# A change to a kernel

A Trainium2 kernel in raw Bass. Each change is traced through the code before it is run; then its result is given, and at the end why.

## The inputs

From the reference program:

~~~python
D_MODEL = 1024
BATCH = 1
SEQ = 512
DEPTH = 2
DEC_BATCH = 8
DEC_SEQ = 4
PAST_LEN = 512
PAGE_SIZE = 128
N_MIXERS = 2
N_ATTN_LAYERS = (DEPTH + 1) // 2
N_REC_LAYERS = DEPTH // 2
N_HEADS = 16
HEAD_DIM = D_MODEL // N_HEADS
KV_GROUPS = 2
HEADS_PER_GROUP = N_HEADS // KV_GROUPS
CMP_BLOCK = 32
CMP_STRIDE = 16
CMP_HIDDEN = 256
SEL_BLOCK = 64
SEL_TOPK = 16
WINDOW = 512
Q_BLOCK = 64
NSA_Q_COLS = N_HEADS * HEAD_DIM
NSA_KV_COLS = 6 * KV_GROUPS * HEAD_DIM
NSA_IN_COLS = NSA_Q_COLS + NSA_KV_COLS + 3 * N_HEADS
ATTN_SCALE = HEAD_DIM ** -0.5
FORCE_SCORE = 1e6
NEG_INF = -1e30
D_RNN = D_MODEL
RG_BLOCKS = 4
RG_BLOCK_DIM = D_RNN // RG_BLOCKS
RG_CONV = 4
RG_C = 8.0
D_FF = 3 * D_MODEL
FFN_CONV = 3
D_PLE = 256
ALPHA = (2 * DEPTH) ** 0.25
BETA = (8 * DEPTH) ** -0.25
LN_EPS = 1e-5
kernel_name = 'nsa_rglru_convffn_hybrid_step'
~~~

The reference program's inputs, by name, type and shape:

~~~text
x_prompt: float32 [1, 512, 1024]
x_sample: float32 [8, 4, 1024]
cache_nsa_kv: float32 [1, 40, 128, 4, 2, 64]
cache_nsa_win: float32 [1, 8, 512, 2, 2, 64]
state_rglru_h: float32 [1, 8, 1024]
state_rglru_conv: float32 [1, 8, 3, 1024]
state_ffn_conv: float32 [2, 8, 2, 6144]
page_table: int32 [8, 4]
p_prompt: float32 [2, 1, 512, 256]
p_sample: float32 [2, 8, 4, 256]
nsa_w_in: float32 [1, 1024, 1840]
nsa_w_out: float32 [1, 1024, 1024]
nsa_cmp_pe: float32 [1, 2, 32, 64]
nsa_cmp_w1: float32 [1, 2, 32, 64, 256]
nsa_cmp_b1: float32 [1, 2, 256]
nsa_cmp_w2: float32 [1, 2, 256, 64]
rg_w_in: float32 [1, 1024, 2048]
rg_conv_w: float32 [1, 4, 1024]
rg_conv_b: float32 [1, 1024]
rg_gate_a_w: float32 [1, 4, 256, 256]
rg_gate_a_b: float32 [1, 1024]
rg_gate_x_w: float32 [1, 4, 256, 256]
rg_gate_x_b: float32 [1, 1024]
rg_lambda: float32 [1, 1024]
rg_w_out: float32 [1, 1024, 1024]
ffn_w_up: float32 [2, 1024, 6144]
ffn_conv_w: float32 [2, 3, 6144]
ffn_conv_b: float32 [2, 6144]
ffn_w_down: float32 [2, 3072, 1024]
ln_mix_g: float32 [2, 1024]
ln_mix_b: float32 [2, 1024]
ln_ffn_g: float32 [2, 1024]
ln_ffn_b: float32 [2, 1024]
ple_w_proj: float32 [2, 256, 1024]
ple_w_gate: float32 [2, 1024, 1024]
~~~

## The kernel

This version passes the check below. Parts that the changes do not touch are left out, as marked.

~~~python
from contextlib import ExitStack
import numpy as np
import concourse.bass as bass
from concourse import mybir
F32 = mybir.dt.float32
F32R = mybir.dt.float32r
BF16 = mybir.dt.bfloat16
I32 = mybir.dt.int32
ALU = mybir.AluOpType
ACT = mybir.ActivationFunctionType
AX_X = mybir.AxisListType.X
P = 128
D = 1024
KT = D // P
SEQ = 512
NB, NS = 8, 4
HALF = 272
HP = 256
TOK = 2 * HALF
# ... lines 20 to 22 left out
NJ = 8
PAGES = 4
NC = 31
SCALE = HD ** -0.5
NEG = -1e30
ALPHA = 4 ** 0.25
EPS = 1e-5
FT = 24
THIRD = 8
CH = KT * P
OPW = 4624
# ... lines 34 to 42 stand in the diff
    taker, pair, bank, last_user = [], [], [], []
    piece, load_after, slot_of, turn_of, load_order = [], [], [], [], []
    turns, slot_freed = [0] * 4, [None] * 4
    where, piece_at = {}, {}
# ... lines 47 to 53 left out
    def new_piece(kind, at):
        piece.append((kind, at))
# ... lines 56 to 60 left out
    def item(who, p, its_banks, pieces):
        o = len(taker)
        taker.append(who)
        pair.append(p)
        bank.append(its_banks)
        for c in pieces:
            last_user[c] = o
        return o
    def plain(name, tiles, takers, chunks_of, pair_of=None):
# ... lines 70 to 72 left out
        for _ in range(n_chunks):
# ... lines 74 to 78 left out
        for n in range(tiles):
            p = pair_of(n) if pair_of else len(taker) % 2
            item(takers(n), p, (2 * p, 2 * p + 1), [base + c for c in chunks_of(n)])
    def crossed(name):
        first_piece[name], first_item[name] = len(piece), len(taker)
        for d in range(2):
            slots = (2, 3, next_slot(), next_slot())
            c = [chunk(slot) for slot in slots]
            if d == 0:
                load_order[-2:-2] = c[0:2]
                load_order.extend(c[2:4])
# ... lines 90 to 108 stand in the diff
    plain("w_out", 8, lambda n: "dve", one)
    for layer in (0, 1):
        if layer == 1:
# ... lines 112 to 117 left out
        for t in range(3):
            plain(f"up{layer}{t}", 16, lambda n: "act", one, lambda n: (1, 0, 2, 3)[n % 4])
            if t in CROSSED:
# ... lines 121 to 127 left out
    before = [sorted({x for b in bank[o] for x in [max((x for x in range(o) if b in bank[x]), default=None)] if x is not None})
              for o in range(len(bank))]
# ... lines 130 to 132 left out
 SLOT_OF, TURN_OF, WHERE, PIECE_AT) = plan()
N_CHUNKS, N_PIECES = len(SLOT_OF), len(PIECE)
RAWS, SLOTS, AHEAD = 2, 4, 3
def taken(o):
    return TAKER[o], sum(1 for t in TAKER[:o + 1] if t == TAKER[o])
# ... lines 138 to 150 left out
def build(nc, a, outs):
    ctx = ExitStack()
    with ctx:
        def sb(name, cols, dt=F32, parts=P):
            return ctx.enter_context(nc.sbuf_tensor(name, [parts, cols], dt))
        def sem(name):
            return ctx.enter_context(nc.semaphore(name))
# ... lines 158 to 160 left out
        HI, LO = sb("HI", SLOTS * CH, F32R), sb("LO", SLOTS * CH, F32R)
# ... lines 162 to 164 left out
        GL_AT = X_AT - 4 * OPW
        GH_AT = GL_AT - 4 * OPW
# ... lines 167 to 188 left out
        (CACHE, VM, KS, QS, KC, GT, GS, _, KT4, KR, XPR, VH_), at = carve(0, sizes)
        (_, W2, HPR, AT, _, GTC, _, HS), _ = carve(at, [128, 256, 128, 578, 30, TOK, 0, 1024])
# ... lines 191 to 199 left out
        (PB,), _ = carve(at, [2048])
# ... lines 201 to 213 left out
        LATER = [nc.alloc_sbuf_tensor_at(f"LATER{e}", [P, 96], F32, offset=GH_AT - 4 * 256 + 384 * e)[:, :] for e in range(2)]
# ... lines 215 to 219 left out
        (PP, SQ, RS, LT), at_ln = carve(0, [KT * TOK, 2 * TOK, TOK, 2 * TOK])
        at_taps = NA - (9 * U + 3 * HALF + 48 * 34)
        (EXT, CV, G1, PR_EVEN, ST, CS), _ = carve(at_taps, [4 * U, 4 * U, U, 3 * HALF, 48 * 16, 48 * 18])
        (MP, _, DELTA, PRAW), _ = carve(at_ln, [TOK, TOK, TOK, 2 * TOK])
        XS2 = over("XS2", ARENA_AT, at_ln + TOK, TOK)
        BLOCK, TRIO = 4 * P, 3 * HALF
        (TF, PR_ODD, SUMS, MORE), at_end = carve(4 * TRIO, [4 * TRIO, TOK, 2 * BLOCK, 2 * CH])
# ... lines 227 to 235 stand in the diff
        (REC, RR, VV, REXT, RCV, RTM, LAST), _ = carve(0, [KT * TOK, KT * TOK, KT * TOK, 2 * UR, UR, 2 * TOK, 8 * 36])
        GB = nc.alloc_sbuf_tensor_at("GB", [P, KT * TOK], F32, offset=GL_AT)[:, :]
        def t3(ap, n=KT):
            return ap.rearrange("p (k t) -> p k t", k=n)
        X3, PP3, REC3, RR3, VV3, GB3 = t3(X[:, :]), t3(PP), t3(REC), t3(RR), t3(VV), t3(GB)
        XH3, XL3 = t3(XH[:, 0:KT * TOK]), t3(XL[:, 0:KT * TOK])
        GH3, GL3 = t3(GH[:, 0:KT * TOK]), t3(GL[:, 0:KT * TOK])
        OPERANDS = ((XH, XL, XH3, XL3), (GH, GL, GH3, GL3))
# ... lines 244 to 254 left out
        def product_halves(p):
            if p % 2:
                return halves(PR_ODD)
            return PR_EVEN.rearrange("p (s t) -> p s t", s=3)[:, 0:3:2, :]
        def banks(o):
            b = 2 * PAIR[o]
            return PS[:, b:b + 2, 0:HALF]
# ... lines 262 to 268 stand in the diff
        act_chain, dve_chain, pool_chain = sem("act_chain"), sem("dve_chain"), sem("pool_chain")
        phase_end = sem("phase_end")
        x_back = sem("x_back")
# ... lines 272 to 296 left out
        delta_ready, x_biased = sem("delta_ready"), sem("x_biased")
# ... lines 298 to 302 left out
        prod_done = sem("prod_done")
# ... lines 304 to 313 left out
        PROD0 = (2, 2 + 24 + 8 + 2)
# ... lines 315 to 396 left out
            def did(self, ins):
                self.n += 1
                ins.then_inc(self.s, 1)
            def sync(self):
                self.eng.wait_ge(self.s, self.n)
        def wait_taken(eng, o):
            who, n = taken(o)
            eng.wait_ge(act_took if who == "act" else dve_took, n)
        def up_item(layer, m):
            return O0[f"up{layer}{m // 16}"] + m % 16
        def down_item(layer, t, n):
            return O0[f"down{layer}{t}"] + n
        def product_item(layer, t, d, step, q):
            return WHERE[f"down{layer}{t}", d, step, q]
        def product_piece(layer, t, d, step, q):
            return PIECE_AT[f"down{layer}{t}", d, step, q]
        def product_bank(o):
# ... lines 414 to 423 stand in the diff
            return FIRST_BLOCK[n]
        def at_phase(eng, n):
            eng.wait_ge(phase_end, 3 * n)
            if n == 1:
                eng.wait_ge(tr_done, 2)
            elif n == 2:
                eng.wait_ge(ot_done, 2)
            elif n == 3:
                eng.wait_ge(tile_done, O0["rec"])
        def landed(eng, c):
            eng.wait_ge(raw_landed[SLOT_OF[c]], 16 * TURN_OF[c])
        def nth(c):
            return sum(1 for kind, _ in PIECE[:c + 1] if kind == PIECE[c][0])
        def split_source(c):
            kind, at = PIECE[c]
            return SUMS if kind == "sums" else RAW_HOME[SLOT_OF[at]]
        def split_hi(act, c):
            kind, at = PIECE[c]
# ... lines 442 to 444 left out
            elif kind == "main":
                act.wait_ge(s4_summed, nth(c))
            elif kind == "sums":
                act.wait_ge(s1_summed, 2 * nth(c))
            else:
                act.wait_ge(s3_summed, nth(c))
            if c >= SLOTS:
                act.wait_ge(tile_done, LAST_USER[c - SLOTS] + 1)
            nc.scalar.activation(HI[:, s * CH:(s + 1) * CH], split_source(c), ACT.Copy).then_inc(hi_ready, 1)
        def split_lo(dve, c):
            s = c % SLOTS
            dve.wait_ge(hi_ready, c + 1)
            nc.vector.tensor_tensor(LO[:, s * CH:(s + 1) * CH], split_source(c),
                                    HI[:, s * CH:(s + 1) * CH].bitcast(F32), ALU.subtract).then_inc(lo_ready, 1)
        class Splits:
            def __init__(self, eng, fn):
                self.eng, self.fn, self.c, self.cap = eng, fn, 0, N_PIECES
            def after(self, o, more=0):
                self.upto(min((USED_UP[o] if o >= 0 else 0) + AHEAD + more, self.cap))
            def upto(self, c):
                while self.c < c:
                    if self.c < N_PIECES:
                        self.fn(self.eng, self.c)
                    self.c += 1
        block = ctx.enter_context(nc.Block())
        @block.sync
        def _(sp):
            W = a["w_stream"]
            def load(c):
                sp.dma_start(RAW_HOME[SLOT_OF[c]], W[c * P:(c + 1) * P, :]).then_inc(raw_landed[SLOT_OF[c]], 16)
# ... lines 475 to 479 left out
            for c in LOAD_ORDER[RAWS:]:
                if LOAD_AFTER[c] is not None:
                    sp.wait_ge(lo_ready, LOAD_AFTER[c] + 1)
# ... lines 483 to 506 left out
        def _(pool):
# ... lines 508 to 555 left out
            pool.wait_ge(act_took, 7)
            gsc = a["gate_scratch"]
            with nc.allow_non_contiguous_dma(reason="48 gates per sampled token, 4 bytes each"):
                for h in range(2):
                    for bs in range(4 * NS):
                        rows = gsc[h].rearrange("(b j s) r -> b s j r", b=4, j=NJ)[bs // NS, bs % NS]
                        pool.dma_start(rows, GTC[0:48, h * HALF + HP + bs:h * HALF + HP + bs + 1]).then_inc(gate_dma, 16)
# ... lines 563 to 594 left out
            def tail(layer, ph):
# ... lines 596 to 599 left out
                def first_tap(t, n):
# ... lines 601 to 610 left out
                    pool.wait_ge(prod_done, 8 * t + (PROD0[layer] + n // 2 - 1))
                    g.tensor_copy(CS[:, 144 * t + 18 * f:144 * t + 18 * f + 2], e[:, SEQ:SEQ + 2]).then_inc(pool_chain, 1)
                    g.tensor_copy(CS[:, 144 * t + 18 * f + 2:144 * t + 18 * f + 18].rearrange("p (b c) -> p b c", b=NB),
# ... lines 614 to 693 stand in the diff
                chain.n += 2 * 48
                chain.sync()
                pool.dma_start(outs["ffn_conv"][layer], CS[:, :]).then_inc(out_dma, 16)
# ... lines 697 to 708 left out
        def _(act):
# ... lines 710 to 737 left out
            for n in range(15):
                act.wait_ge(tile_done, n + 1)
# ... lines 740 to 749 left out
                elif n == 6:
                    s.activation(halves(GTC[0:48, :]), o[0:48, :, :], ACT.Sigmoid).then_inc(act_took, 1)
                else:
# ... lines 753 to 755 left out
                    chain.did(s.activation(QF[:, j, :].rearrange("p (h t) -> p h t", h=2), o[:, :, 0:HP], ACT.Copy,
                                           scale=SCALE))
# ... lines 758 to 773 left out
            def q_hi(at):
                for j in range(at, at + 4, 2):
                    for gg in range(2):
                        rows = slice(64 * gg, 64 * gg + 64)
# ... lines 778 to 888 left out
            def sample_exps(v):
                u = 64 + v
                nm, _, sm, _ = maxima(v)
# ... lines 892 to 929 left out
            def centred(idx, o0, layer=None):
                def part(k):
                    if k < FUSED:
                        act.wait_ge(d_ready, FUSED * idx + k + 1)
                    else:
                        act.wait_ge(dve_took, taken(o0 + k)[1])
                    if layer is not None:
                        s.activation(with_params(OPERANDS[1 - layer][0])[:, k, :, 0:HALF], halves(X3[:, k, :]), ACT.Copy,
                                     scale=par(f"ln_mg{layer}", k)).then_inc(dg_hi, 1)
                    s.activation(SQ8[k], X3[:, k, :], ACT.Square).then_inc(sq_ready, 1)
                for k in range(KT):
                    if k == 7:
                        part(7)
                    act.wait_ge(tile_done, o0 + k + 1)
                    splits.after(o0 + k)
                    if k == 2:
                        act.wait_ge(shift_done, idx + 1)
                        s.activation(halves(MP), PS[:, 4:6, 0:HALF], ACT.Copy, scale=4.0).then_inc(shift_took, 1)
# ... lines 948 to 954 left out
            def root(idx):
                act.wait_ge(v_ready, idx + 1)
                s.activation(RS, LT[:, 0:TOK], ACT.Abs_reciprocal_sqrt).then_inc(r0_ready, 1)
# ... lines 958 to 960 left out
            def tail(layer):
                if layer == 0:
                    s.activation(SMALL[:, 508:509], SMALL[:, 1:2], ACT.Copy).then_inc(mid_hi, 1)
                ah, _, ah3, _ = OPERANDS[layer]
                _, _, bh3, _ = OPERANDS[1 - layer]
                up0 = up_item(layer, 0)
                nb = 48 * layer
                def tap_source(m):
# ... lines 969 to 971 left out
                    act.wait_ge(tile_done, o + 1)
# ... lines 973 to 980 left out
                    s.activation(es[:, :, :, 2:6], src[:, :, HP:HALF].rearrange("p h (b s) -> p h b s", b=4),
                                 ACT.Identity, bias=bias).then_inc(act_took, 1)
                def gelu(p):
                    n = 2 * (p % 8)
                    act.wait_ge(ext_free, EXT0[layer] + 2 * p + 1)
                    act.wait_ge(prod_done, PROD0[layer] + p)
                    s.activation(G1[:, 0:UO], CV[:, (n % 4) * U:(n % 4) * U + UO], ACT.Gelu_apprx_tanh).then_inc(gelu_done, 1)
                def product_hi(p):
                    act.wait_ge(prod_done, PROD0[layer] + p + 1)
                    if p // 8 in CROSSED and p % 2 == 0:
                        act.wait_ge(t1_sum, 4 * crossed_before(layer, p // 8) + p % 8 // 2 + 1)
                        s.activation(bh3[:, p % 8, :], PR_EVEN[:, 0:TOK], ACT.Copy).then_inc(mid_hi, 1)
                    else:
                        s.activation(halves(bh3[:, p % 8, :]), product_halves(p), ACT.Copy).then_inc(mid_hi, 1)
                def operand_hi(t, j):
# ... lines 996 to 1006 stand in the diff
                splits.after(up0)
                tap_source(0)
# ... lines 1009 to 1020 left out
                for t in range(3):
                    for n in range(16):
# ... lines 1023 to 1025 left out
                        if t == 0 and n < 9:
                            act.wait_ge(tile_done, o + 1)
# ... lines 1028 to 1032 left out
                        if t == 0:
                            if n == 6:
                                gelu(1)
                                product_hi(1)
                            else:
                                if n in highs:
                                    product_hi(highs[n])
# ... lines 1040 to 1042 left out
                            if n >= 12:
                                for k in (2 * n - 24, 2 * n - 23):
                                    act.wait_ge(in_lo, IN_COUNT[f"ln1_{layer}"] + k + 1)
                                    s.activation(X3[:, k, :], X3[:, k, :], ACT.Identity, bias=par(f"ln_mb{layer}", k)).then_inc(x_biased, 1)
                        elif n == 15:
                            pass
                        elif n % 2:
# ... lines 1050 to 1070 stand in the diff
                idx = 2 * layer + 1
                centred(idx, down_item(layer, 2, 0))
                def proj(k):
                    o = O0[f"proj{layer}"] + k
                    act.wait_ge(tile_done, o + 1)
# ... lines 1076 to 1079 left out
                    s.activation(halves(PP3[:, k, :]), banks(o), ACT.Copy).then_inc(act_took, 1)
# ... lines 1081 to 1095 left out
                for k in range(KT):
                    o = O0[f"gate{layer}"] + k
                    if layer == 1 and k == 7:
                        act.wait_ge(y_ready, 14)
                        act.wait_ge(last_half, 1)
                        s.activation(LT[:, TOK:TOK + HALF], banks(o)[:, 0, :], ACT.Sigmoid).then_inc(last_gate, 1)
                        act.wait_ge(tile_done, o + 1)
                        s.activation(LT[:, TOK + HALF:2 * TOK], banks(o)[:, 1, :], ACT.Sigmoid).then_inc(act_took, 1)
                        continue
                    act.wait_ge(tile_done, o + 1)
                    if k >= 2:
                        act.wait_ge(y_ready, 8 * layer + k - 1)
                    s.activation(halves(LT[:, (k % 2) * TOK:(k % 2 + 1) * TOK]), banks(o), ACT.Sigmoid)\
                        .then_inc(act_took, 1)
                    splits.after(o)
                    if layer == 0:
                        act.wait_ge(y_ready, k + 1)
                        s.activation(XH3[:, k, :], X3[:, k, :], ACT.Copy).then_inc(in_hi, 1)
                        if k == 3:
                            act.wait_ge(lam_ready, 1)
                            s.activation(SMALL[:, 40:48], SMALL[:, 40:48], ACT.Exp, scale=-1.0).then_inc(sp_ready, 1)
# ... lines 1117 to 1119 left out
            for n in range(8):
                o = O0["rec"] + n
                act.wait_ge(tile_done, o + 1)
# ... lines 1123 to 1201 left out
        def _(dve):
# ... lines 1203 to 1251 left out
            def q_lo(at):
                for j in range(at, at + 4, 2):
                    for gg in range(2):
                        dve.wait_ge(q_split, j + gg + 1)
                        rows, other = slice(64 * gg, 64 * gg + 64), slice(64 - 64 * gg, 128 - 64 * gg)
# ... lines 1257 to 1279 left out
            for n in range(8):
# ... lines 1281 to 1283 left out
                if n % 2:
# ... lines 1285 to 1288 left out
                    rows = lambda ap: ap.rearrange("p (r c) -> p r c", c=32)
# ... lines 1290 to 1305 left out
                if n == 3:
                    q_lo(0)
                    dve.wait_ge(w2_took, 1)
                    for gg in range(2):
                        rows = slice(64 * gg, 64 * gg + 64)
# ... lines 1311 to 1321 left out
                if n == 5:
                    dve.wait_ge(qk_hi, 4)
                    for gg in range(2):
                        rows = slice(64 * gg, 64 * gg + 64)
# ... lines 1326 to 1430 left out
            def sample_max(x):
                u = 64 + x
                nm, nm2, _, _ = maxima(x)
# ... lines 1434 to 1458 left out
            def sample_scales(x):
                _, _, sums, sc = maxima(x)
# ... lines 1461 to 1468 left out
            def sample_sum(x):
                hb, gg = x // 2, x % 2
                _, _, _, sc = maxima(x)
# ... lines 1472 to 1518 left out
            def residual(o, k, scale):
                dve.wait_ge(tile_done, o + 1)
                dve.wait_ge(dve_took, taken(o)[1] - 1)
                v.scalar_tensor_tensor(out=halves(X3[:, k, :]), in0=halves(X3[:, k, :]), scalar=scale,
                                       in1=banks(o), op0=ALU.mult, op1=ALU.add).then_inc(dve_took, 1)
# ... lines 1524 to 1658 left out
            def tail(layer):
                _, _, ah3, al3 = OPERANDS[layer]
                ah, al = OPERANDS[layer][0:2]
                _, _, bh3, bl3 = OPERANDS[1 - layer]
# ... lines 1663 to 1720 left out
                def product(p):
# ... lines 1722 to 1727 left out
                    if p >= 2:
                        thirds = crossed_before(layer, (p - 2) // 8) + ((p - 2) // 8 in CROSSED)
                        pairs = 4 * thirds - (3 - (p - 2) % 8 // 2 if (p - 2) // 8 in CROSSED else 0)
                        dve.wait_ge(t_sum, 3 * pairs)
                    chain.did(v.tensor_tensor(out[:, :, 0:HP], G1[:, 0:SEQ].rearrange("p (h t) -> p h t", h=2),
                                              cv[:, 0:SEQ].rearrange("p (h t) -> p h t", h=2), ALU.mult))
                    v.tensor_tensor(out[:, :, HP:HALF].rearrange("p h (b s) -> p h b s", b=4),
                                    seqs(G1), seqs(CV[:, (n % 4) * U:(n % 4 + 1) * U]), ALU.mult).then_inc(prod_done, 1)
                def product_lo(p):
                    dve.wait_ge(mid_hi, MID_COUNT[f"ffn{layer}"] + p + 1)
                    dve.wait_ge(prod_done, PROD0[layer] + p + 1)
                    if p // 8 in CROSSED and p % 2 == 0:
                        sub_lo(bl3[:, p % 8, :], PR_EVEN[:, 0:TOK], bh3[:, p % 8, :], mid_lo)
                    else:
                        sub_lo(halves(bl3[:, p % 8, :]), product_halves(p), halves(bh3[:, p % 8, :]), mid_lo)
                def operand_lo(t, j):
# ... lines 1744 to 1792 stand in the diff
                            splits.after(up0 + lead[n])
                        taps(16 * t + n)
                        if n == 15 and t in CROSSED:
# ... lines 1796 to 1824 stand in the diff
                centred(idx, down_item(layer, 2, 0), 1.0)
                for k in range(2):
                    splits.after(O0[f"proj{layer}"] + k)
# ... lines 1828 to 1858 left out
                for k in range(KT):
                    o = O0[f"gate{layer}"] + k
                    lt = LT[:, (k % 2) * TOK:(k % 2 + 1) * TOK]
                    if layer == 1 and k == 7:
                        for h, (gate, at, done) in enumerate(((last_gate, 1, y_half), (act_took, taken(o)[1], y_ready))):
# ... lines 1864 to 1866 left out
                            v.scalar_tensor_tensor(out=half(X3[:, k, :], h), in0=half(X3[:, k, :], h),
                                                   scalar=par(f"ln_fb{layer}", k), in1=half(PP3[:, k, :], h),
                                                   op0=ALU.add, op1=ALU.add).then_inc(done, 1)
                        continue
                    dve.wait_ge(act_took, taken(o)[1])
# ... lines 1872 to 1897 left out
            for n in range(8):
# ... lines 1899 to 1916 left out
                for h in range(2):
                    rows = RCV[:, SEQ + 3 + 28 * h:SEQ + 31 + 28 * h].rearrange("p (b c) -> p b c", b=4)[:, :, 0:4]
# ... lines 1919 to 2018 left out
        def _(pe):
            mm, tr = nc.tensor.matmul, nc.tensor.transpose
# ... lines 2021 to 2066 left out
            for n in range(8):
# ... lines 2068 to 2074 left out
                for m in range(8):
                    for w, parts in ((wt(HI, c, m), (h_, l_)), (wt(LO, c, m), (h_,))):
                        for x in parts:
                            first, last = m == 0 and x is h_ and len(parts) == 2, m == 7 and len(parts) == 1
# ... lines 2079 to 2196 left out
            def other_scores(x):
                hb, gg = x // 2, x % 2
                rows = slice(64 * gg, 64 * gg + 64)
# ... lines 2200 to 2331 left out
            def tail(layer):
# ... lines 2333 to 2335 left out
                def operand(step, j):
# ... lines 2337 to 2341 left out
                    at = j * TRIO + {"p6": 0, "p7": 1, "p4": 2}[step] * HALF
                    return TH[:, at:at + HALF], TL[:, at:at + HALF]
                def one_product(t, d, step, q, js=range(4)):
                    o, c = product_item(layer, t, d, step, q), product_piece(layer, t, d, step, q)
                    if js[0] == 0:
                        ready(o, c)
                    for j in js:
                        if step in ("p1", "p2", "p3", "p5"):
                            pe.wait_ge(mid_lo, 8 * t + mid0 + 2 * j + (2 if step in ("p2", "p3") else 1))
                        else:
                            pe.wait_ge(t_lo, 4 * crossed_before(layer, t) + j + 1)
                        at = (c % SLOTS) * CH + (q * BLOCK + j * P if step == "p5" else
# ... lines 2354 to 2362 stand in the diff
                for t in range(3):
                    up = O0[f"up{layer}{t}"], C0[f"up{layer}{t}"]
                    for n in range(16):
# ... lines 2366 to 2368 left out
                        elif m == 3:
# ... lines 2370 to 2376 left out
                    if t in CROSSED:
                        one_product(t, 0, "p1", 0)
                        one_product(t, 0, "p1", 1)
# ... lines 2380 to 2387 stand in the diff
                        continue
                    o0, c0 = O0[f"down{layer}{t}"], C0[f"down{layer}{t}"]
                    for n, ks in ((0, range(7)), (1, range(4)), (0, (7,)), (1, range(4, 8))):
# ... lines 2391 to 2554 left out
~~~

## The check

Each version is built for the chip and then run in the instruction-level simulator with its race detector on. The run must end, and the outputs must be finite and agree with the reference within bounds. A version can fail by a data race, a semaphore race, a deadlock, NaN or inf, wrong values, a read of memory that it has not written, or a refusal by the build. The simulator fills memory that was never written with NaN and refuses most reads of bytes that still belong to an earlier tile.

## Change 1, to the kernel above

~~~diff
--- before.py
+++ after.py
@@ -34,9 +34,13 @@
 OPR = OPW // 8
 CUT = 288
 IN_TILES = ["kcmp", "vcmp", "ksel", "vsel", "kwin", "vwin", "gate"] + ["q"] * 8
-CROSSED = (0, 1)
-STEPS = (("p1", 0), ("p1", 1), ("p2", 0), ("p2", 1), ("p3", 0), ("p3", 1), ("p5", 0), ("p5", 1),
-         ("p6", 0), ("p6", 1), ("p7", 0), ("p4", 0), ("p7", 1), ("p4", 1))
+CROSSED = (1,)
+STEPS = (("p1", 0), ("p1", 1), ("p2", 0), ("p2", 1), ("p5", 0), ("p5", 1), ("p6", 0), ("p6", 1),
+         ("p3", 0), ("p7", 0), ("p7", 1), ("p3", 1), ("p4", 0), ("p4", 1))
+SUM_OF = {"p1": 0, "p6": 0, "p7": 0, "p4": 0, "p2": 1, "p5": 2, "p3": 2}
+OPENS = ("p1", "p2", "p5")
+SUM_BANKS = (((2, 3), (0, 1), (4, 5)), ((6, 7), (0, 1), (2, 3)))
+INTO = {"p1": (0, 0), "p2": (0, 0), "p5": (1, 1), "p6": (0, 1), "p3": (0, 1), "p7": (1, 1), "p4": (1, 0)}
 PIECE_OF = {"p1": "first", "p2": "first", "p3": "main", "p6": "main", "p5": "sums", "p7": "lower", "p4": "lower"}
 def plan():
     first_piece, first_item, first_chunk = {}, {}, {}
@@ -90,19 +94,18 @@
             else:
                 load_order.extend((c[0], c[2], c[1], c[3]))
             at = {}
-            for kind, pairs in (("first", (0, 1)), ("main", (0, 1)), ("sums", (None,)), ("lower", (0, 1))):
+            for kind, pairs in (("first", (0, 1)), ("sums", (None,)), ("main", (0, 1)), ("lower", (0, 1))):
                 for q in pairs:
                     at[kind, q] = new_piece(kind, None if q is None else c[2 * q + (kind == "lower")])
                     if kind == "main":
                         slot_freed[slots[2 * q]] = at[kind, q]
                     elif kind == "lower":
                         slot_freed[slots[2 * q + 1]] = at[kind, q]
-            for i, (step, q) in enumerate(STEPS):
+            for step, q in STEPS:
                 kind = PIECE_OF[step]
                 x = at[kind, None if kind == "sums" else q]
                 piece_at[name, d, step, q] = x
-                where[name, d, step, q] = item("act" if step == "p1" else "dve", None,
-                                               ((2, 3, 0, 1, 4, 5, 6, 7)[(14 * d + i) % 8],), [x])
+                where[name, d, step, q] = item("dve", None, (SUM_BANKS[d][SUM_OF[step]][q],), [x])
     one = lambda n: [n]
     plain("w_in", 15, lambda n: "act", one)
     plain("cmp", 8, lambda n: "dve" if n % 2 else "act", one)
@@ -227,9 +230,6 @@
         assert at_end <= at_taps, (at_end, at_taps)
         TH, TL = over("TH", ARENA_AT, 0, 4 * TRIO), over("TL", ARENA_AT, 4 * TRIO, 4 * TRIO)
         RAW_HOME = [RAW[:, 0:CH], RAW[:, CH:2 * CH], MORE[:, 0:CH], MORE[:, CH:2 * CH]]
-        SPARE = [nc.alloc_sbuf_tensor_at(f"SPARE{i}", [P, HALF], F32, offset=GH_AT + 4 * ((i - 2) * OPW + KT * TOK))[:, :]
-                 for i in range(4)]
-        FIRST_SUM, SECOND_SUM = (SPARE[0], SPARE[2]), (SPARE[1], SPARE[3])
         SQ8 = [PP[:, k * TOK:(k + 1) * TOK] for k in range(KT)]
         EV = (SQ[:, 0:TOK], SQ[:, TOK:2 * TOK])
         XSUM_ = LT[:, TOK:2 * TOK]
@@ -262,7 +262,7 @@
         raw_landed = [sem(f"raw_landed{i}") for i in range(4)]
         s1_summed, s2_summed, s3_summed, s4_summed = (sem("s1_summed"), sem("s2_summed"), sem("s3_summed"),
                                                       sem("s4_summed"))
-        t1_sum, t_sum, t_hi, t_lo, x_added = sem("t1_sum"), sem("t_sum"), sem("t_hi"), sem("t_lo"), sem("x_added")
+        t1_sum, t_sum, t_hi, t_lo = sem("t1_sum"), sem("t_sum"), sem("t_hi"), sem("t_lo")
         hi_ready, lo_ready = sem("hi_ready"), sem("lo_ready")
         tile_done = sem("tile_done")
         act_took, dve_took = sem("act_took"), sem("dve_took")
@@ -414,10 +414,7 @@
             return PS[:, BANK[o][0], 0:HALF]
         def x_half(k, h):
             return X3[:, k, h * HALF:(h + 1) * HALF]
-        sums_split_at = ((8, 11, 13), (5, 9, 13), (5, 9, 13))
-        X_ORDER = ((0, 0, 0), (1, 0, 0), (0, 0, 1), (1, 0, 1), (0, 1, 1), (0, 1, 0), (1, 1, 1), (1, 1, 0))
-        def x_added_by(layer, t, d, q, row, h):
-            return max(0, 8 * (2 * crossed_before(layer, t) + d) + X_ORDER.index((q, row, h)) + 1)
+        sums_split_at = (5, 9, 13)
         def crossed_before(layer, t):
             return len(CROSSED) * layer + sum(1 for x in CROSSED if x < t)
         def transposed(n):
@@ -614,80 +611,9 @@
                                   es[:, :, 4:6]).then_inc(pool_chain, 1)
                     g.tensor_scalar(cv, e[:, 0:UO], par(f"conv{layer}", col), par(f"conv{layer}", col + 3), ALU.mult, ALU.add)\
                         .then_inc(tap0_done, 1)
-                def second_less_first(t, j):
-                    done = 4 * crossed_before(layer, t) + j
-                    pool.wait_ge(prod_done, PROD0[layer] + 8 * t + 2 * j + 1)
-                    g.tensor_tensor(PR_EVEN[:, HALF:2 * HALF], PR_EVEN[:, 2 * HALF:3 * HALF], PR_EVEN[:, 0:HALF], ALU.subtract)\
-                        .then_inc(t1_sum, 1)
-                    pool.wait_ge(t1_sum, done + 1)
-                def operand_sums(t, j):
-                    done = 3 * (4 * crossed_before(layer, t) + j)
-                    at = lambda i: TF[:, j * TRIO + i * HALF:j * TRIO + (i + 1) * HALF]
-                    pool.wait_ge(prod_done, PROD0[layer] + 8 * t + 2 * j + 2)
-                    g.tensor_tensor(at(0), PR_ODD[:, HALF:TOK], PR_EVEN[:, HALF:2 * HALF], ALU.subtract).then_inc(t_sum, 1)
-                    g.tensor_tensor(at(1), PR_ODD[:, HALF:TOK], PR_EVEN[:, 2 * HALF:3 * HALF], ALU.subtract).then_inc(t_sum, 1)
-                    pool.wait_ge(t_sum, done + 1)
-                    g.tensor_tensor(at(2), at(0), PR_ODD[:, 0:HALF], ALU.subtract).then_inc(t_sum, 1)
-                def rows(t, d, q):
-                    upper = RAW_HOME[SLOT_OF[PIECE[product_piece(layer, t, d, "p1", q)][1]]]
-                    lower = RAW_HOME[SLOT_OF[PIECE[product_piece(layer, t, d, "p7", q)][1]]]
-                    return [r.rearrange("p (k e c) -> p e k c", k=4, e=2) for r in (upper, lower)]
-                def pairs_before(t, d, q):
-                    return 4 * crossed_before(layer, t) + 2 * d + q
-                def s1(t, d, q):
-                    upper, lower = rows(t, d, q)
-                    landed(pool, PIECE[product_piece(layer, t, d, "p7", q)][1])
-                    if d or t or layer:
-                        name = (layer, t, 0) if d else (layer, t - 1, 1) if t else (layer - 1, CROSSED[-1], 1)
-                        pool.wait_ge(lo_ready, product_piece(*name, "p5", 0) + 1)
-                    g.tensor_tensor(SUMS[:, q * BLOCK:(q + 1) * BLOCK].rearrange("p (k c) -> p k c", k=4), lower[:, 0], lower[:, 1],
-                                    ALU.add).then_inc(s1_summed, 1)
-                def s3(t, d, q):
-                    upper, lower = rows(t, d, q)
-                    landed(pool, PIECE[product_piece(layer, t, d, "p1", q)][1])
-                    g.tensor_tensor(lower[:, 0], upper[:, 0], lower[:, 0], ALU.subtract).then_inc(s3_summed, 1)
-                def s2(t, d, q):
-                    upper, _ = rows(t, d, q)
-                    pool.wait_ge(lo_ready, product_piece(layer, t, d, "p1", q) + 1)
-                    pool.wait_ge(s1_summed, pairs_before(t, d, q) + 1)
-                    g.tensor_tensor(upper[:, 0], SUMS[:, q * BLOCK:(q + 1) * BLOCK].rearrange("p (k c) -> p k c", k=4), upper[:, 0],
-                                    ALU.subtract).then_inc(s2_summed, 1)
-                def s4(t, d, q):
-                    upper, _ = rows(t, d, q)
-                    pool.wait_ge(s2_summed, pairs_before(t, d, q) + 1)
-                    g.tensor_tensor(upper[:, 1], upper[:, 1], upper[:, 0], ALU.subtract).then_inc(s4_summed, 1)
-                def next_sums(t):
-                    s1(t, 1, 0)
-                    s3(t, 1, 0)
-                    s2(t, 1, 0)
-                    s4(t, 1, 0)
-                    s1(t, 1, 1)
-                    s3(t, 1, 1)
-                    s2(t, 1, 1)
-                    s4(t, 1, 1)
                 for t in range(3):
                     for n in range(16):
                         first_tap(t, n)
-                        if t not in CROSSED:
-                            continue
-                        if n % 4 == 2:
-                            second_less_first(t, n // 4)
-                        elif n and n % 4 == 0:
-                            operand_sums(t, n // 4 - 1)
-                        if n == 12:
-                            s1(t, 0, 0)
-                            s3(t, 0, 0)
-                        elif n == 13:
-                            s2(t, 0, 0)
-                            s4(t, 0, 0)
-                            s1(t, 0, 1)
-                        elif n == 14:
-                            s3(t, 0, 1)
-                            s2(t, 0, 1)
-                            s4(t, 0, 1)
-                    if t in CROSSED:
-                        operand_sums(t, 3)
-                        next_sums(t)
                     if t == CROSSED[-1]:
                         pool.wait_ge(lo_ready, product_piece(layer, t, 1, "p4", 0) + 1)
                         pool.dma_start(PRAW[:, :], a["p"][layer]).then_inc(p_landed, 16)
@@ -996,11 +922,6 @@
                     done = 4 * crossed_before(layer, t) + j
                     act.wait_ge(t_sum, 3 * done + 3)
                     s.activation(TH[:, j * TRIO:(j + 1) * TRIO], TF[:, j * TRIO:(j + 1) * TRIO], ACT.Copy).then_inc(t_hi, 1)
-                def first_product(t, d, q):
-                    o = product_item(layer, t, d, "p1", q)
-                    act.wait_ge(tile_done, o + 1)
-                    act.wait_ge(x_added, x_added_by(layer, t, d - 1, q, 1, 0))
-                    s.activation(FIRST_SUM[q], product_bank(o), ACT.Copy).then_inc(act_took, 1)
                 delta(2 * layer)
                 root(2 * layer)
                 hi = lambda k: normal_hi(2 * layer, k, ah3, in_hi, par(f"ln_mb{layer}", k))
@@ -1050,21 +971,19 @@
                             gelu(8 * t + n // 2)
                         elif n:
                             product_hi(8 * t + n // 2 - 1)
-                        if t in CROSSED and n in sums_split_at[t]:
-                            operand_hi(t, sums_split_at[t].index(n))
-                    if t not in CROSSED:
-                        product_hi(8 * t + 7)
-                        continue
-                    for d in range(2):
-                        first_product(t, d, 0)
-                        first_product(t, d, 1)
-                        if d == 0:
-                            product_hi(8 * t + 7)
-                        for step, q in STEPS[2:]:
-                            o = product_item(layer, t, d, step, q)
-                            splits.upto(IN_A_ROW[o] + SLOTS)
-                            if d == 0 and step == "p2" and q == 0:
-                                operand_hi(t, 3)
+                        if t in CROSSED and n in sums_split_at:
+                            operand_hi(t, sums_split_at.index(n))
+                    product_hi(8 * t + 7)
+                    if t in CROSSED:
+                        for d in range(2):
+                            for step, q in STEPS:
+                                splits.upto(IN_A_ROW[product_item(layer, t, d, step, q)] + SLOTS)
+                                if (d, step, q) == (0, "p1", 1):
+                                    operand_hi(t, 3)
+                    elif t < 2:
+                        for n in range(8):
+                            act.wait_ge(tile_done, down_item(layer, t, n) + 1)
+                            splits.after(down_item(layer, t, n))
                 chain.n += 48
                 act.wait_ge(p_landed, 16 * (layer + 1))
                 s.activation(ah[:, 0:2 * TOK], PRAW, ACT.Copy).then_inc(ph_ready, 1)
@@ -1744,49 +1663,60 @@
                     dve.wait_ge(t_hi, 4 * crossed_before(layer, t) + j + 1)
                     at = slice(j * TRIO, (j + 1) * TRIO)
                     sub_lo(TL[:, at], TF[:, at], TH[:, at], t_lo)
-                def into_x(t, d, q, row, h, o, last=True, sign=ALU.add):
+                def second_less_first(t, j):
+                    dve.wait_ge(prod_done, PROD0[layer] + 8 * t + 2 * j + 1)
+                    v.tensor_tensor(PR_EVEN[:, HALF:2 * HALF], PR_EVEN[:, 2 * HALF:3 * HALF], PR_EVEN[:, 0:HALF], ALU.subtract)\
+                        .then_inc(t1_sum, 1)
+                def operand_sums(t, j):
+                    at = lambda i: TF[:, j * TRIO + i * HALF:j * TRIO + (i + 1) * HALF]
+                    dve.wait_ge(prod_done, PROD0[layer] + 8 * t + 2 * j + 2)
+                    dve.wait_ge(t1_sum, 4 * crossed_before(layer, t) + j + 1)
+                    v.tensor_tensor(at(0), PR_ODD[:, HALF:TOK], PR_EVEN[:, HALF:2 * HALF], ALU.subtract).then_inc(t_sum, 1)
+                    v.tensor_tensor(at(1), PR_ODD[:, HALF:TOK], PR_EVEN[:, 2 * HALF:3 * HALF], ALU.subtract).then_inc(t_sum, 1)
+                    dve.wait_ge(t_sum, 3 * (4 * crossed_before(layer, t) + j) + 1)
+                    v.tensor_tensor(at(2), PR_ODD[:, 0:HALF], at(0), ALU.subtract).then_inc(t_sum, 1)
+                def rows(t, d, q):
+                    upper = RAW_HOME[SLOT_OF[PIECE[product_piece(layer, t, d, "p1", q)][1]]]
+                    lower = RAW_HOME[SLOT_OF[PIECE[product_piece(layer, t, d, "p7", q)][1]]]
+                    return [r.rearrange("p (k e c) -> p e k c", k=4, e=2) for r in (upper, lower)]
+                def sums_of_rows(q):
+                    return SUMS[:, q * BLOCK:(q + 1) * BLOCK].rearrange("p (k c) -> p k c", k=4)
+                def pairs_before(t, d, q):
+                    return 4 * crossed_before(layer, t) + 2 * d + q
+                def s1_s3(t, d, q):
+                    upper, lower = rows(t, d, q)
+                    landed(dve, PIECE[product_piece(layer, t, d, "p7", q)][1])
+                    if d or crossed_before(layer, t):
+                        name = (layer, t, 0) if d else (layer, CROSSED[CROSSED.index(t) - 1], 1) if t != CROSSED[0] else \
+                            (layer - 1, CROSSED[-1], 1)
+                        dve.wait_ge(lo_ready, product_piece(*name, "p5", 0) + 1)
+                    v.tensor_tensor(sums_of_rows(q), lower[:, 0], lower[:, 1], ALU.add).then_inc(s1_summed, 1)
+                    landed(dve, PIECE[product_piece(layer, t, d, "p1", q)][1])
+                    dve.wait_ge(s1_summed, pairs_before(t, d, q) + 1)
+                    v.tensor_tensor(lower[:, 0], upper[:, 0], lower[:, 0], ALU.subtract).then_inc(s3_summed, 1)
+                def s2_s4(t, d, q):
+                    upper, _ = rows(t, d, q)
+                    dve.wait_ge(lo_ready, product_piece(layer, t, d, "p1", q) + 1)
+                    dve.wait_ge(s3_summed, pairs_before(t, d, q) + 1)
+                    v.tensor_tensor(upper[:, 0], sums_of_rows(q), upper[:, 0], ALU.subtract).then_inc(s2_summed, 1)
+                    dve.wait_ge(s2_summed, pairs_before(t, d, q) + 1)
+                    v.tensor_tensor(upper[:, 1], upper[:, 1], upper[:, 0], ALU.subtract).then_inc(s4_summed, 1)
+                touched = set()
+                def one_product(t, d, step, q):
+                    o = product_item(layer, t, d, step, q)
+                    row, h = INTO[step]
                     k = 4 * d + 2 * q + row
                     if t == 0:
                         dve.wait_ge(x_biased, KT * layer + k + 1)
-                    else:
-                        dve.wait_ge(x_added, 16 * crossed_before(layer, t))
-                    ins = v.scalar_tensor_tensor(out=x_half(k, h), in0=x_half(k, h), scalar=1.0 if t else ALPHA,
-                                                 in1=product_bank(o), op0=ALU.mult, op1=sign)
-                    if last:
-                        ins.then_inc(dve_took, 1)
-                    else:
-                        chain.did(ins)
-                def one_product(t, d, step, q):
-                    o = product_item(layer, t, d, step, q)
-                    bank, a_, b_ = product_bank(o), FIRST_SUM[q], SECOND_SUM[q]
+                    scale = 1.0 if t or (k, h) in touched else ALPHA
+                    touched.add((k, h))
                     dve.wait_ge(tile_done, o + 1)
-                    if step == "p2":
-                        into_x(t, d, q, 0, 0, o)
-                    elif step == "p3":
-                        into_x(t, d, q, 0, 1, o)
-                    elif step == "p5":
-                        wait_taken(dve, product_item(layer, t, d, "p1", q))
-                        dve.wait_ge(x_added, x_added_by(layer, t, d - 1, q, 1, 1))
-                        v.tensor_tensor(b_, a_, bank, ALU.add).then_inc(dve_took, 1)
-                    elif step == "p6":
-                        wait_taken(dve, product_item(layer, t, d, "p5", q))
-                        chain.did(v.tensor_tensor(b_, b_, bank, ALU.add))
-                        dve.wait_ge(x_added, x_added_by(layer, t, d, q, 0, 0))
-                        v.tensor_tensor(a_, a_, bank, ALU.add).then_inc(dve_took, 1)
-                    elif step == "p7":
-                        into_x(t, d, q, 1, 1, o, last=False)
-                        wait_taken(dve, product_item(layer, t, d, "p6", q))
-                        v.tensor_tensor(a_, a_, bank, ALU.add).then_inc(dve_took, 1)
-                    else:
-                        into_x(t, d, q, 1, 0, o, sign=ALU.subtract)
-                def x_add(t, d, step, q):
-                    row, h, what = {"p2": (0, 0, FIRST_SUM), "p6": (0, 1, SECOND_SUM), "p7": (1, 1, SECOND_SUM),
-                                    "p4": (1, 0, FIRST_SUM)}[step]
-                    if step == "p2":
-                        wait_taken(dve, product_item(layer, t, d, "p1", q))
-                    wait_taken(dve, product_item(layer, t, d, step, q))
-                    at = x_half(4 * d + 2 * q + row, h)
-                    v.tensor_tensor(at, at, what[q], ALU.add).then_inc(x_added, 1)
+                    if (step, q) == ("p1", 0):
+                        dve.wait_ge(dve_took, taken(o)[1] - 1)
+                    elif step not in OPENS or step == "p2":
+                        wait_taken(dve, product_item(layer, t, d, {"p2": "p1", "p6": "p1", "p3": "p6", "p7": "p5", "p4": "p7"}[step], q))
+                    v.scalar_tensor_tensor(out=x_half(k, h), in0=x_half(k, h), scalar=scale, in1=product_bank(o), op0=ALU.mult,
+                                           op1=ALU.add).then_inc(dve_took, 1)
                 for t in range(3):
                     for n in range(16):
                         if t == 0 and n in lead:
@@ -1796,29 +1726,44 @@
                             product(8 * t + 7)
                         if t or n >= 9:
                             splits.after(up_item(layer, 16 * t + n), more=1 if t in CROSSED and n >= 12 else 0)
-                        if n == 15 and t in CROSSED:
-                            pass
-                        elif n % 2:
+                        if n % 2 and not (n == 15 and t in CROSSED):
                             product(8 * t + n // 2)
-                        elif n:
+                        elif n and n % 2 == 0:
                             product_lo(8 * t + n // 2 - 1)
-                        if t in CROSSED and n in sums_split_at[t]:
-                            operand_lo(t, sums_split_at[t].index(n))
+                        if t not in CROSSED:
+                            continue
+                        if n % 4 == 1:
+                            second_less_first(t, n // 4)
+                        elif n % 4 == 3:
+                            operand_sums(t, n // 4)
+                        if n in sums_split_at:
+                            operand_lo(t, sums_split_at.index(n))
+                        if n in (12, 13):
+                            s1_s3(t, 0, n - 12)
+                        elif n == 14:
+                            s2_s4(t, 0, 0)
                     product_lo(8 * t + 7)
-                    if t not in CROSSED:
-                        continue
-                    for d in range(2):
-                        done = product_item(layer, t, d, "p1", 1)
-                        for step, q in STEPS[2:]:
-                            one_product(t, d, step, q)
-                            if step in ("p2", "p6", "p7", "p4"):
-                                x_add(t, d, step, q)
-                            splits.upto(IN_A_ROW[done] + SLOTS)
-                            done = product_item(layer, t, d, step, q)
-                            if d == 0 and step == "p3" and q == 1:
-                                operand_lo(t, 3)
-                        splits.upto(IN_A_ROW[done] + SLOTS)
-                dve.wait_ge(x_added, 16 * len(CROSSED) * (layer + 1))
+                    if t in CROSSED:
+                        s2_s4(t, 0, 1)
+                        for d in range(2):
+                            for step, q in STEPS:
+                                if (d, step, q) == (0, "p1", 1):
+                                    operand_lo(t, 3)
+                                one_product(t, d, step, q)
+                                splits.upto(IN_A_ROW[product_item(layer, t, d, step, q)] + SLOTS)
+                                if (d, step, q) == (0, "p7", 1):
+                                    s1_s3(t, 1, 0)
+                                elif (d, step, q) == (0, "p3", 1):
+                                    s2_s4(t, 1, 0)
+                                elif (d, step, q) == (0, "p4", 0):
+                                    s1_s3(t, 1, 1)
+                                elif (d, step, q) == (0, "p4", 1):
+                                    s2_s4(t, 1, 1)
+                    elif t < 2:
+                        for n in range(8):
+                            dve.wait_ge(x_biased, KT * layer + n + 1)
+                            residual(down_item(layer, t, n), n, 1.0 if t else ALPHA)
+                            splits.after(down_item(layer, t, n))
                 dve.wait_ge(ph_ready, layer + 1)
                 sub_lo(al[:, 0:2 * TOK], PRAW, ah[:, 0:2 * TOK], pl_ready)
                 idx = 2 * layer + 1
@@ -2354,9 +2299,9 @@
                                                  (2 * j + (1 if step in ("p2", "p3", "p4") else 0)) * P)
                         w = slice(at, at + P)
                         xh, xl = operand(step, j)
-                        mm(product_bank(o), HI[:, w], xh, start=j == 0, stop=False)
-                        mm(product_bank(o), HI[:, w], xl, start=False, stop=False)
-                        ins = mm(product_bank(o), LO[:, w], xh, start=False, stop=j == 3)
+                        mm(product_bank(o), HI[:, w], xh, start=j == 0 and step in OPENS, stop=False, skip_group_check=True)
+                        mm(product_bank(o), HI[:, w], xl, start=False, stop=False, skip_group_check=True)
+                        ins = mm(product_bank(o), LO[:, w], xh, start=False, stop=j == 3, skip_group_check=True)
                     if js[-1] == 3:
                         ins.then_inc(tile_done, 1)
                 pe.wait_ge(gb_ready, 2 * layer + 2)
@@ -2380,8 +2325,7 @@
                         for js in (range(3), range(3, 4)):
                             one_product(t, 0, "p2", 0, js)
                             one_product(t, 0, "p2", 1, js)
-                            one_product(t, 0, "p3", 0, js)
-                        for step, q in STEPS[5:]:
+                        for step, q in STEPS[4:]:
                             one_product(t, 0, step, q)
                         for step, q in STEPS:
                             one_product(t, 1, step, q)
~~~

### Trace

1. Hunks in order.
 - Plan constants: CROSSED becomes (1,); STEPS is reordered; SUM_OF, OPENS, SUM_BANKS and INTO are new.
 - `crossed`: pieces go first, sums, main, lower; every product is taken by "dve"; banks come from SUM_BANKS.
 - SPARE, FIRST_SUM, SECOND_SUM and semaphore `x_added` leave.
 - `sums_split_at` becomes one tuple; X_ORDER leaves.
 - Pool: operand sums (PR_EVEN, TF) and weight sums (SUMS, raw slots) leave.
 - ACT: `first_product` leaves; the loops over products and over the plain down of t=0 change.
 - DVE: gains both kinds of sums, a new `one_product`, and residuals for t=0.
 - PE: `start` only for OPENS, group check skipped, STEPS[4:].

2. Algebra. S1=A21+A22, S3=A11-A21, S2=S1-A11, S4=A12-S2; T1=B12-B11, T2=B22-T1, T3=B22-B12. `at(2)` is now B21-T2, the negative of the old T4, so p4 can be added. Bank sum 0 holds P1, then P1+P6, then +P7, then +P4. Sum 2 holds P5, then P5+P3. INTO adds P1 and P2 to (0,0), P1+P6 and P5+P3 to (0,1), P5 and P1+P6+P7 to (1,1), and the last sum to (1,0). These are the right four blocks.

3. Does reading a bank mid-accumulation hurt? d=0: sum 0 in banks 2,3, sum 1 in 0,1, sum 2 in 4,5. Only p1, p2 and p5 set `start`, one group per bank. The Trainium skill's PSUM page allows a synchronised read of a partial sum within a group. `before` lists each bank's latest earlier item, so p6 depends on p1's taker. The body of `ready` is left out. No fault is shown.

4. Does X race on DVE? `("p1", 0)` waits for dve_took at taken-1, which covers all earlier writers. p2 waits for p1 and p3 for p6, each having written the same block; p7 waits for p5. p6, p5 and p4 touch blocks whose last writers p1,0 already waited for. Scale is 1.0 for t=1, and t=0 applies ALPHA in `residual` after x_biased. Closed. The removed x_added wait before `centred` rests on left-out lines; `residual`, which waits for dve_took, is the visible form.

5. Operand sums. n=1: product(8) precedes `second_less_first(1, 0)`. n=3: product(9) precedes `operand_sums(1, 0)`, t_sum reaching 3. Product 10 computes thirds=1, pairs=4-3=1 and waits for 3. j=3 runs at n=15 and `operand_hi(t, 3)` after p1,1. TL lies on TF, and `sub_lo` waits for t_hi. Order holds.

6. Pieces, numbered from the base of up t=1: up 0..15; d=0 f0=16, f1=17, s=18, m0=19, m1=20, l0=21, l1=22; d=1 f0=23, f1=24, s=25, m0=26, m1=27. DVE `splits.after(..., more=1)` goes up to USED_UP+4. At n=12 the bound is 17 (f0), n=13: 18 (f1), n=14: 19 (s), n=15: 20 (m0). Piece 18 needs s1_summed 2, and s1 is issued at n=12 and n=13. Piece 19 needs s4_summed 1, issued at the end of n=14. The first half is thus timed exactly.

7. Now d=0's products. USED_UP and IN_A_ROW are defined in left-out lines. `USED_UP[o] if o >= 0 else 0` treats "before item 0" as zero, so item o's own use counts; IN_A_ROW reads as the unbroken prefix of pieces used up through o. That bound plus SLOTS matches `act.wait_ge(tile_done, LAST_USER[c - SLOTS] + 1)`: piece c becomes splittable once c-4 is finished. After p1 the prefix is 16, bound 20. p2,0: 21 (m1). p2,1: 22 (l0). p5,1: 23 (l1). p3,0 finishes m0: prefix 20, bound 24 (f0 of d=1). p3,1 finishes m1: bound 25 (f1).

8. p4,0 is the last user of l0 (piece 21): prefix 22, bound 26, so piece 25, the sums piece of d=1, is split here. On ACT `act.wait_ge(s1_summed, 2 * nth(c))` with nth=2 in layer 0 waits for 4.

9. Who brings s1_summed to 4? The increments are s1_s3(1,0,0), s1_s3(1,0,1), s1_s3(1,1,0) after p7,1, and s1_s3(1,1,1). The last one sits in `elif (d, step, q) == (0, "p4", 0)`, which follows `splits.upto(...)` of that same trip. Before reaching it, DVE runs `split_lo` for piece 25: `dve.wait_ge(hi_ready, c + 1)`. So DVE waits for ACT's hi of piece 25, ACT waits for s1_summed 4, and the value is 3 with the fourth increment behind DVE's wait.

10. Could something else close the circle? Pool no longer forms sums, and no other engine increments s1_summed. The old DVE loop passed IN_A_ROW of the preceding item (`done`), and Pool made s1 independently; both margins are gone. If IN_A_ROW excluded item o, piece 25 would fall to p4,1 and the circle would open; the `o >= 0` form and the ring wait speak for inclusion.

11. Data loads do not intervene: the chunk for lower, q=1 of d=1 loads after l1's lo, issued at p5,1. It has landed, and the missing line is only DVE's own later instruction. The m0 piece of d=1 at p4,1 needs s4_summed 3, supplied after p3,1, so that neighbour is fine.

12. Weighing: sums, banks and X order check out. The circle at p4,0 of layer 0, t=1 would be certain on every schedule, given the inclusive count. The forecast is a hang there, with DVE and ACT waiting on each other; the remaining doubt is the unprinted definition of IN_A_ROW.

Verdict before the run: it deadlocks (chance of passing: 27 in 100).

### Result

The version deadlocked.

~~~text
DeadlockException: Deadlock detected!
simulate(): machine quiescent with 6 timeline(s) still parked — deadlock:
  Core 0: DVE waits for ACT, ACT waits for DVE.
  Core 0: DVE is stuck at I-7168 (TensorTensor, kernel.py:454): hi_ready (Sem112) is 80 and must be >= 81. ACT I-4044 (Activation, kernel.py:450) would add 1, but comes 1 instruction after I-4043, where ACT is stuck; 154 more instructions would add to it.
  Core 0: ACT is stuck at I-4043 (EventSemaphore, just before kernel.py:450): s1_summed (Sem104) is 3 and must be >= 4. DVE I-7171 (TensorTensor, kernel.py:1693) would add 1, but comes 2 instructions after I-7168, where DVE is stuck; 4 more instructions would add to it.
  Core 0: SP is stuck at I-499 (DMACopy, kernel.py:471): lo_ready (Sem113) is 80 and must be >= 83. DVE I-7168 (TensorTensor, kernel.py:454) would add 1, but DVE is stuck at it; 154 more instructions would add to it.
  Core 0: PE is stuck at I-14957 (EventSemaphore, just before kernel.py:2302): lo_ready (Sem113) is 80 and must be >= 81. DVE I-7168 (TensorTensor, kernel.py:454) would add 1, but DVE is stuck at it; 154 more instructions would add to it.
  Core 0: PL is stuck at I-2187 (DMACopy, kernel.py:619): lo_ready (Sem113) is 80 and must be >= 84. DVE I-7168 (TensorTensor, kernel.py:454) would add 1, but DVE is stuck at it; 154 more instructions would add to it.
~~~

## Trying a fix

Steps 8 to 10 found it. `hi_ready` 80 against 81 is the `sums` piece of d=1 at `kernel.py:454`; ACT has `s1_summed` 3 against 4, and I-7171 at line 1693 stands behind that `split_lo`. The fourth sum must precede the p4,0 `splits.upto`.

~~~diff
--- before.py
+++ after.py
@@ -1756,5 +1756,4 @@
                                 elif (d, step, q) == (0, "p3", 1):
                                     s2_s4(t, 1, 0)
-                                elif (d, step, q) == (0, "p4", 0):
                                     s1_s3(t, 1, 1)
                                 elif (d, step, q) == (0, "p4", 1):
~~~

After p3,1 the fourth sum is issued before DVE asks for piece 25. Its lower chunk waits only for piece 22's lo, issued at p5,1, and the old SUMS were split earlier; `s2_s4(t, 1, 1)` still follows it. The remaining `s4_summed` and `s3_summed` waits also have their increments ahead. What could fail is the part never reached: the second half's banks, the third pass, or ordering before `centred`. Chance of passing: 72 in 100.

The patched version passed the check.

The run confirms that the circle is gone and that no second fault stood behind it in the simulator; the patched version was not run on a chip. The patch cures the fault and adds no wait. It gives up one thing: the update of X for p4, q=0 now stands behind the fourth sum and its landing waits. The forecast's account of the loads and of the p5,1 split rested on left-out lines, which it did not say.

## Why change 1 failed

Where another engine gives a result only after a wait that an in-order queue feeds, the queue must hold the feeding instruction ahead of its own wait for that result. `split_hi` and `split_lo` set the two waits.

Before the change Pool issued `s1`, and DVE's loop used the preceding item's `IN_A_ROW[done]`.

A chip would hang too: the Trainium skill calls the ACT and DVE queues strict FIFO and lists unsatisfiable semaphore waits as a cause of hangs.

The trace in hindsight. The trace's forecast was right. Steps 8 and 9 decided it, giving the piece, the trip and the values 3 and 4. With 55 pieces before the up tiles of t=1, the trace's local piece 25 is piece 80 of the whole plan.

Steps 7 and 8 guessed the left-out `IN_A_ROW` as counting the current item. The stop bears that out: the missing increment comes 2 instructions after the stuck one, with no further product between them, which fits p4, q=0. Step 11's load order rested on the left-out `LOAD_AFTER` lines. SP's stall at 83 likely agrees, but does not prove it. Steps 3 to 5, on banks, X and operand sums, were not run to the end in the failing version; the patched version leaves those lines alone and its run passed.

To carry over. When work that feeds another engine's wait moves onto an in-order queue that also waits for that engine's result, list for each loop trip which pieces the split bound reaches, and check that every increment they need from that queue is issued on it before its own wait for the result.
